# A change to a kernel

A Trainium2 kernel in raw Bass. Each change is traced through the code before it is run; then its result is given, and at the end why.

## The inputs

From the reference program:

~~~python
D_MODEL = 1024
BATCH = 1
SEQ = 256
DEPTH = 1
N_META = 16
POOL_WIDTH = D_MODEL // 2
POOL_WINDOWS = (2, 4, 8, 16)
POOL_GROUP = POOL_WIDTH // len(POOL_WINDOWS)
N_HEADS = 8
HEAD_DIM = 64
ATTN_WIDTH = N_HEADS * HEAD_DIM
Q_BLOCK = 128
RMS_EPS = 1e-6
IN_SIZES = (POOL_WIDTH, POOL_WIDTH, ATTN_WIDTH, ATTN_WIDTH, ATTN_WIDTH, ATTN_WIDTH, N_HEADS, D_MODEL, D_MODEL)
N_IN = 2 * POOL_WIDTH + 4 * ATTN_WIDTH + N_HEADS + 2 * D_MODEL
DEPTH_2 = 2
CHUNK = 64
EPS = 1e-6
N_A_LAYERS = DEPTH_2 // 2
N_B_LAYERS = DEPTH_2 - N_A_LAYERS
A_HEADS = 6
A_HEAD_DIM = 128
A_WIDTH = A_HEADS * A_HEAD_DIM
CONV_K = 4
B_HEADS = 6
QK_NOPE = 128
QK_ROPE = 64
V_HEAD = 128
Q_LORA = 256
KV_LORA = 256
B_WIDTH = B_HEADS * V_HEAD
ROPE_THETA = 10000.0
N_MEM = 256
MEM_HEADS = 4
MEM_HEAD_DIM = 64
MEM_WIDTH = MEM_HEADS * MEM_HEAD_DIM
D_FF = 2816
MIX_WIDTH = A_WIDTH + MEM_WIDTH
A_IN = 4 * A_WIDTH + 2 * A_HEADS + MEM_WIDTH
B_IN = Q_LORA + MEM_WIDTH
_drawn_inputs = setup_inputs
def setup_inputs(seed=0):
    out = dict(first_inputs(seed))
    for name, value in second_inputs(seed + 1).items():
        if name != "x":
            out[name + "_2"] = value
    return out
def setup_inputs(seed=0):
    import zlib
    import numpy as np
    out = dict(_drawn_inputs(seed))
    spreads = {}
    factors = {'norm_g': 4.756,
     'ffn1_norm_2': 4.481,
     'mix_norm_2': 3.507,
     'ffn2_norm_2': 5.605,
     'mem_norm_2': 8.0,
     'a_out_norm_2': 5.469,
     'b_q_norm_2': 8.0,
     'kv_in_norm_2': 8.0,
     'kv_lat_norm_2': 8.0,
     'final_norm_2': 2.814}
    for name, (base, spread) in spreads.items():
        noise = np.random.default_rng([zlib.crc32(name.encode()), seed]).standard_normal(out[name].shape)
        drawn = base * np.exp(spread * noise) if base else spread * noise
        out[name] = __import__('jax').numpy.asarray(drawn.astype(out[name].dtype))
    for name, factor in factors.items():
        out[name] = (out[name] * factor).astype(out[name].dtype)
    return out
~~~

## The kernel

This version passes the check below. Parts that the changes do not touch are left out, as marked.

~~~python
from contextlib import ExitStack
import numpy as np
import concourse.bass as bass
from concourse import mybir
F32 = mybir.dt.float32
F32R = mybir.dt.float32r
I32 = mybir.dt.int32
ALU = mybir.AluOpType
ACT = mybir.ActivationFunctionType
AX = mybir.AxisListType
P = 128
D = 1024
KC = D // P
SEQ = 256
META = 16
TOK = META + SEQ
X_ROW = TOK + 48
# ... lines 18 to 20 left out
DH, DK = 6, 128
# ... lines 22 to 45 left out
RING = 4
UNIT = 11 * P
# ... lines 48 to 87 left out
K_ID = 0
# ... lines 89 to 106 left out
def kind(a):
# ... lines 108 to 112 left out
def program(nc, dram, out):
    with ExitStack() as ctx:
        def place(name, at, shape, dtype=F32):
            return (nc.alloc_sbuf_tensor_at(name, list(shape), dtype, offset=at),
                    (at + int(np.prod(shape[1:])) * 4 + 31) // 32 * 32)
        x, at = place("x", (nc.sbuf_base + 31) // 32 * 32, [P, KC, SEQ])
        xs, _ = place("xs", at + 32, [P, KC, 2, SEQ], F32R)
        xs_hi, xs_lo = xs[:, :, 0], xs[:, :, 1]
        at_raw = at + 4 * 2 * KC * TOK
        xg, at = place("xg", at_raw - 32 - 4 * 2 * KC * X_ROW, [P, 2, KC, X_ROW], F32R)
        xg_hi, xg_lo = xg[:, 0, :, 0:TOK], xg[:, 1, :, 0:TOK]
        assert at <= at_raw
        raw, at = place("raw", at_raw, [P, RAW, 2, UNIT])
        w_hi, at = place("w_hi", at, [P, RING, UNIT], F32R)
        w_lo, at = place("w_lo", at, [P, RING, UNIT], F32R)
        acc, at = place("acc", at, [P, TOK])
        sq, at = place("sq", at, [P, 2, TOK])
        root, at = place("root", at, [P, TOK])
        rstd, at = place("rstd", at, [P, TOK])
# ... lines 132 to 137 stand in the diff
        cos, at = place("cos", at, [P, SEQ])
        sin, at = place("sin", at, [P, SEQ])
        small, at = place("small", at, [P, 96])
        free0 = at
        h_both, at = place("h_both", free0, [P, 2, FT, SEQ], F32R)
        h_hi, h_lo = h_both[:, 0], h_both[:, 1]
        mix_end = at
        gate_n, at = place("gate_n", at, [P, 2, SEQ])
        gate_s, at = place("gate_s", at, [P, 2, SEQ])
        hid, at_kv = place("hid", at, [P, 2, SEQ])
        xk_hi, at = place("xk_hi", at_kv, [P, KC, SEQ], F32R)
        xk_lo, at = place("xk_lo", at, [P, KC, SEQ], F32R)
        assert at <= nc.sbuf_usable_end
        c_kv, at = place("c_kv", free0 + 10 * 4 * SEQ, [P, 2, SEQ])
        c_hi, at = place("c_hi", at, [P, 2, SEQ], F32R)
        c_lo, at = place("c_lo", at, [P, 2, SEQ], F32R)
        rot_k, at = place("rot_k", at, [P, 2, SEQ])
        k_nope, at = place("k_nope", at_kv, [P, 6, SEQ])
        k_rope, at = place("k_rope", at, [P, 2, SEQ])
        v_mla, at = place("v_mla", at, [P, 2, 6 * P])
        v_pad_b, at = place("v_pad_b", at, [P, 2, 2, 192])
        assert at <= nc.sbuf_usable_end
        final, _ = place("final", at_kv, [P, 2, D])
        qz, at_k1 = place("qz", free0, [P, 8, SEQ])
# ... lines 162 to 168 stand in the diff
        turns4, _ = place("turns4", at, [P, 4, SEQ])
        z_pool, at_u = place("z_pool", at_z, [P, 4, SEQ])
        u1, at = place("u1", at_u, [P, 4, TOK])
# ... lines 172 to 174 left out
        y1, at = place("y1", at_y, [P, 4, SEQ])
        assert at <= nc.sbuf_usable_end
        x0, at = place("x0", at_g, [P, KC, TOK])
        wf = par[:, 0:184]
        wf_hi, at = place("wf_hi", at, [P, 184], F32R)
        wf_lo, at = place("wf_lo", at, [P, 184], F32R)
        assert at <= at_m
        s1, at = place("s1", at_g, [P, 8, N_MASK1])
        pool_tmp, at = place("pool_tmp", at, [P, 2, TOK])
        assert at <= at_m
        sq_in, _ = place("sq_in", at_m, [P, KC, TOK])
        cb, at = place("cb", at_m, [P, 8, TOK])
        assert at <= nc.sbuf_usable_end
        lf, at = place("lf", at_z, [8, SEQ + META])
        lf2, at = place("lf2", at, [8, SEQ + META])
        c8, at = place("c8", at, [8, TOK])
        assert at <= at_u
        pos, at = place("pos", at_u, [P, SEQ], I32)
        ang, at = place("ang", at, [P, SEQ])
        turn, at = place("turn", at, [P, SEQ])
        assert at <= at_u + 4 * 4 * TOK
        pool_hi, at = place("pool_hi", free0, [P, 4, SEQ], F32R)
        pool_lo, at = place("pool_lo", at, [P, 4, SEQ], F32R)
        assert at <= at_k1
        y_hi, at = place("y_hi", at_u, [P, 8, SEQ], F32R)
        assert at <= at_g
        y_lo, at = place("y_lo", at_k1, [P, 8, SEQ], F32R)
        mem_hi, at = place("mem_hi", at_g, [P, KC, SEQ], F32R)
        mem_lo, at = place("mem_lo", at, [P, KC, SEQ], F32R)
        gated, at = place("gated", at_z, [P, 2, 512])
        merged, at = place("merged", at_y, [P, 2, SEQ])
        kqv, at = place("kqv", free0, [P, 18, SEQ])
        gate_a, at = place("gate_a", at, [P, DH, SEQ])
        qm_a, at_w = place("qm_a", at, [P, 2, SEQ])
        cx, at = place("cx", at_w, [P, 2, SEQ + 4])
        cy, at = place("cy", at, [P, 2, SEQ])
        csq, at_b = place("csq", at, [P, 4, SEQ])
        inv_x, at = place("inv_x", at_w, [P, GROUPS, 3, P])
        inv_c, at = place("inv_c", at, [P, GROUPS, 3, P])
# ... lines 214 to 218 left out
        sp1, at = place("sp1", at_s, [38, SEQ])
        sp2, at = place("sp2", at, [38, SEQ])
        om_a, _ = place("om_a", at_s, [P, 2, SEQ])
# ... lines 222 to 225 left out
        dec, at = place("dec", at_d, [P, DH, SEQ])
        at_n = at + DH * SEQ * 4
        inv_f, at = place("inv_f", at_d, [P, GROUPS, 3, P])
        inv_d, at = place("inv_d", at, [P, GROUPS, 3, P])
        d_t, at = place("d_t", at, [P, DH, 2, P])
        assert at <= at_n
        o_t, _ = place("o_t", at_d, [P, 2, DH, P])
        n_lo, at_a = place("n_lo", at_n, [P, DH, 2, P])
        state, at = place("state", at_n, [P, DH, P])
        vn0, at = place("vn0", at, [P, DH, P])
        a_t, at = place("a_t", at_a, [P, 2 * DH, P])
        assert at <= nc.sbuf_usable_end
        wba, at = place("wba", at_a, [P, 394])
        wba_hi, at = place("wba_hi", at, [P, 394], F32R)
        wba_lo, at = place("wba_lo", at, [P, 394], F32R)
# ... lines 241 to 243 left out
        triangles = [place(f"triangles{i}", tails[2 + i], [P, n, P])[0] for i, n in enumerate((3, 3, 2))]
        v_pad_a = [place(f"v_pad_a{i}", tails[5 + i], [P, 2, 192])[0] for i in range(2)]
        k_odd, at = place("k_odd", at_l, [P, 2, SEQ])
        assert at <= at_b
        cat_hi_a, at = place("cat_hi_a", free0, [P, 8, SEQ], F32R)
        cat_lo_a, at = place("cat_lo_a", at, [P, 8, SEQ], F32R)
        lat, at = place("lat", free0, [P, 2, SEQ])
        lat_hi, at = place("lat_hi", at, [P, 2, SEQ], F32R)
        lat_lo, at = place("lat_lo", at, [P, 2, SEQ], F32R)
        rot_s, at_s = place("rot_s", at, [P, 3, SEQ])
        qsq, _ = place("qsq", at, [P, 2, SEQ])
        cat_lo_b, at = place("cat_lo_b", at_s, [P, 8, SEQ], F32R)
        s_b, at = place("s_b", at, [P, 2, 512])
        pt_b, at = place("pt_b", at, [P, 512])
        qm_b, at = place("qm_b", at, [P, MEMH, SEQ])
        sq_b, _ = place("sq_b", at, [P, KC, SEQ])
        q_nope, at = place("q_nope", at, [P, 6, SEQ])
        q_rope, at = place("q_rope", at, [P, 3, SEQ])
        q_raw, _ = place("q_raw", at, [P, 3, SEQ])
        cat_hi_b, at = place("cat_hi_b", at, [P, 8, SEQ], F32R)
        assert at <= mix_end
        eps_c, one_c, half_c = small[:, 0:1], small[:, 1:2], small[:, 2:3]
# ... lines 266 to 271 stand in the diff
        sums = cols[:, 80:104].rearrange("p (c h) -> p c h", c=2)
        k_rate, k_root, kv_scale, k_neg, e_g, q_eps, o_sum = (
            cols[:, a:a + 12].rearrange("p (c h) -> p c h", c=2) for a in (104, 116, 128, 140, 152, 164, 208))
# ... lines 275 to 277 left out
        main = [ctx.enter_context(nc.psum_tensor(f"main{i}", [P, 512], F32)) for i in range(4)]
        side = [ctx.enter_context(nc.psum_tensor(f"side{i}", [P, 512], F32)) for i in range(4)]
        def sem(name):
            return ctx.enter_context(nc.semaphore(name))
# ... lines 282 to 284 left out
        evac = sem("evac")
# ... lines 286 to 291 left out
        xh_ready, xg_ready = sem("xh_ready"), sem("xg_ready")
# ... lines 293 to 296 left out
        ss_ready, root_ready, rstd_ready = sem("ss_ready"), sem("root_ready"), sem("rstd_ready")
        dve_chain, act_chain, pool_chain = sem("dve_chain"), sem("act_chain"), sem("pool_chain")
        consts_set = sem("consts_set")
        small_hi, small_lo, extra_done = sem("small_hi"), sem("small_lo"), sem("extra_done")
# ... lines 301 to 307 left out
        v_out, v_in, v_meta_ready = sem("v_out"), sem("v_in"), sem("v_meta_ready")
# ... lines 309 to 343 left out
        ident = const[:, K_ID:K_ID + P]
# ... lines 345 to 350 left out
        def piece(tensor, u, b, n=1):
            return tensor[:, u % RING, b * P:(b + n) * P]
# ... lines 353 to 368 left out
        def joined_halves(which, t, i=0):
# ... lines 370 to 382 left out
        def packed(g):
            return main[3 - 3 * g]
# ... lines 385 to 388 left out
        def final_bank(t, half):
            return (side[0], side[1], side[2], main[(FIRST_TILE["down_b2"] + 4) % 4])[2 * t + half]
# ... lines 391 to 394 left out
        def triangle(level):
            return triangles[(level - 1) // 3][:, (level - 1) % 3, :].unsqueeze(1).to_broadcast([P, 3, P])
        def level_mask(level):
            mask = const[:, K_LEV + level * P:K_LEV + (level + 1) * P] if level < LEVELS - 1 else triangles[2][:, 1, :]
            return mask.unsqueeze(1).to_broadcast([P, 3, P])
        rec = (main[1], main[2], main[3], main[0])
        def score_bank(a):
            if a == MEM_A:
                return rec[0]
# ... lines 404 to 410 stand in the diff
            def load(s, off=0, step=None):
                name, i = WHERE[s]
# ... lines 413 to 447 left out
        def _(act):
            local = [0]
            def link(ins):
                local[0] += 1
                ins.then_inc(act_chain, 1)
                act.wait_ge(act_chain, local[0])
            def split_hi(u, off=0):
# ... lines 455 to 460 left out
                act.activation(w_hi[:, u % RING, 0:n], raw[:, s % RAW, u % 2, 0:n],
                               ACT.Copy).then_inc(hi_ready, 1)
# ... lines 463 to 470 left out
            def scale_hi(dst, src, g):
                act.activation(dst, src, ACT.Copy, scale=g).then_inc(xh_ready, 1)
            def root_of(name, n, width=D):
                act.wait_ge(ss_ready, NORM[name] + 1)
                if NORM[name] > 0:
                    act.wait_ge(rstd_ready, NORM[name])
                act.activation(root[:, 0:n], side[3][:, 0:n], ACT.Sqrt, bias=eps_c,
                               scale=1.0 / width).then_inc(root_ready, 1)
            def exps(a):
# ... lines 480 to 484 left out
                for t, (c, n) in enumerate(parts):
                    i = 2 * (a % 2) + t
                    act.activation(buf[:, c:c + n], src[:, c:c + n], ACT.Exp, bias=neg_max[:, i:i + 1],
                                   scale=q_scale[:, t:t + 1] if kind(a) == "mla" else SCALE[kind(a)], accum_out=row_sum[:, i:i + 1]).then_inc(exp_ready, 1)
            def copy_pt(a):
                act.wait_ge(pt_ready, a + 1 if kind(a) == "forget" else a + 2)
# ... lines 491 to 493 left out
                act.activation(probs_t(a)[:, 0:n], side[1][:, 0:n], ACT.Copy).then_inc(pt_copied, 1)
# ... lines 495 to 499 left out
            for k in range(KC):
                act.wait_ge(x0_in[k // (KC // 2)], 16)
                scale_hi(xg_hi[:, k, :], x0[:, k, :], gain("in1", k))
                if k == 0:
                    act.activation(wf_hi[:, :], wf, ACT.Copy).then_inc(small_hi, 1)
            act.wait_ge(first_in, 16)
            for i in range(2):
                half = slice(i * KC * P // 2, (i + 1) * KC * P // 2)
                act.activation(w_hi[:, 0, half], raw[:, 0, 0, half], ACT.Copy).then_inc((half_hi, hi_ready)[i], 1)
# ... lines 509 to 515 left out
            for u in range(40):
# ... lines 517 to 524 left out
                if u == 11:
                    act.wait_ge(col_copied, 1)
                    act.wait_ge(v_cleared, 1)
                    for c, at_c in ((0, 0), (64, 128)):
                        ins = act.activation(v1[:, 0, :, at_c:at_c + 64], v_heads(t0 + 9)[:, :, c:c + 64], ACT.Copy,
                                             scale=rc1[:, 1:2])
                    ins.then_inc(v_copied, 1)
                if u == POOL_AT:
                    act.wait_ge(pool_taken, 4)
                    act.activation(y_hi[:, 0:4, :], y1[:, :, :], ACT.Copy).then_inc(y_hi_ready, 1)
# ... lines 535 to 540 stand in the diff
                    act.activation(lf2[:, :], lf2[:, :], ACT.Ln, bias=one_c[0:8, :]).then_inc(f_act, 1)
                if u == 10:
                    act.wait_ge(ang_ready, 1)
# ... lines 544 to 549 left out
                if u == 6:
                    act.wait_ge(c_out, 16)
                    act.dma_start(cb[:, :, :], c_row.rearrange("o n -> (o n)").partition_broadcast(P)
# ... lines 553 to 562 stand in the diff
                    act.wait_ge(scores_ready, 8)
                    act.dma_start(mem_x[:, :, :], dram["mem"]).then_inc(mem_in, 16)
                if u == 23:
                    act.wait_ge(pooled_ready, 4)
                    act.activation(pool_hi[:, :, :], pooled[:, :, :], ACT.Copy).then_inc(pool_hi_ready, 1)
# ... lines 568 to 573 left out
                if u == 27:
                    act.wait_ge(y_done, 1)
                    act.activation(y_hi[:, 4:8, :], y1[:, :, :], ACT.Copy).then_inc(y_hi_ready, 1)
# ... lines 577 to 587 left out
            for m in range(KC):
                act.wait_ge(sum_done, m + 1)
                act.activation(xs_hi[:, m, :], merged[:, m % 2, :], ACT.Copy).then_inc(merged_hi, 1)
# ... lines 591 to 615 left out
            def ffn(which):
# ... lines 617 to 624 left out
                def take_low(dst, n, i):
                    act.wait_ge(unit_used, u0 + n + 1 + i * 8)
                    act.activation(dst, main[(t0 + n) % 4][:, SEQ:2 * SEQ], ACT.Copy).then_inc(low_half, 1)
                def up(t, i=0):
# ... lines 629 to 645 left out
                    act.activation(h_hi[:, row, :], hid[:, t % 2, :], ACT.Copy).then_inc(h_hi_ready, 1)
# ... lines 647 to 663 left out
                else:
                    act.activation(root[:, 0:1], one_c, ACT.Sqrt, bias=eps_c)
                    for m in range(KC):
                        slot(u0 + 2 * m)
                        residual(m, FIRST_TILE["down_" + which], SQ0[then], then, 0, 0)
                        act.activation(scaled[:, m, :], x[:, m, :], ACT.Copy, scale=gain("end2", m)).then_inc(scaled_ready, 1)
# ... lines 670 to 679 left out
            act.activation(wba_hi[:, :], wba[:, :], ACT.Copy).then_inc(small_hi, 1)
# ... lines 681 to 688 left out
            for t in range(26):
# ... lines 690 to 708 left out
                if t == 5:
# ... lines 710 to 713 left out
                    act.activation(small[32:38, 30:31], par[32:38, C_ALOG:C_ALOG + 1], ACT.Exp).then_inc(ba_act, 1)
# ... lines 715 to 744 left out
                if t == 17:
                    act.wait_ge(csum, 12)
                    act.activation(k_odd[64:P, :, :], mem_k[64:P, 0, :, :], ACT.Copy).then_inc(k_moved, 1)
# ... lines 748 to 762 left out
            def copy_packed(g, level):
                act.wait_ge(first_ready, 2 * level - 1 + g)
                act.activation(inv_f[:, g, :, :], by_three(packed(g)), ACT.Copy).then_inc(f_copied, 1)
            for level in range(1, LEVELS):
                for g in range(GROUPS):
                    copy_packed(g, level)
                for g in range(GROUPS):
                    act.wait_ge(x_ready, 2 * level - 1 + g)
                    act.activation(inv_x[:, g, :, :], by_three(product(g)), ACT.Copy).then_inc(x_copied, 1)
# ... lines 772 to 774 left out
            def new_values(dst, j, seen):
                act.wait_ge(rec_pe, seen)
                act.activation(dst[:, 3 * j:3 * j + 3, :], rec[j][:, 0:3 * P], ACT.Copy).then_inc(rec_act, 1)
# ... lines 778 to 810 left out
            act.activation(cat_hi_a[:, 6:8, :], om_a[:, :, :], ACT.Copy).then_inc(cat_hi_ready, 1)
# ... lines 812 to 834 left out
            for t, tile in enumerate((FIRST_TILE["gu_b0"], FIRST_TILE["gu_b0_up"])):
# ... lines 836 to 841 left out
                if t == 1:
                    act.wait_ge(unit_used, first_unit("w_knope") + 1)
                    for h in range(2):
                        act.activation(k_nope[:, h, :], side[h][:, 0:SEQ], ACT.Copy).then_inc(k_taken, 1)
                act.wait_ge(hid_ready, f * FT + t + 1)
                act.activation(h_hi[:, t, :], hid[:, t, :], ACT.Copy).then_inc(h_hi_ready, 1)
                if t == 0:
                    act.wait_ge(lat_done, 2)
                    act.activation(c_hi[:, :, :], c_kv[:, :, :], ACT.Copy).then_inc(lat_hi_ready, 1)
            slot(first_unit("w_knope"))
            act.activation(k_nope[:, 2, :], side[2][:, 0:SEQ], ACT.Copy).then_inc(k_taken, 1)
# ... lines 853 to 855 left out
            act.activation(v_mla[:, 1, 0:512], side[0][:, :], ACT.Copy).then_inc(v_taken, 1)
            act.activation(v_mla[:, :, 512:768], side[1][:, :].rearrange("p (t n) -> p t n", t=2),
                           ACT.Copy).then_inc(v_taken, 1)
# ... lines 859 to 869 left out
            def cat_hi(k, done):
                act.wait_ge(heads_done, done)
                act.activation(cat_hi_b[:, k, :], side[2][:, SEQ:2 * SEQ], ACT.Copy).then_inc(cat_hi_ready, 1)
# ... lines 873 to 924 left out
            act.wait_ge(rstd_ready, NORM["end2"] + 1)
# ... lines 926 to 932 left out
        def _(dve):
            local = [0]
            def link(ins):
                local[0] += 1
                ins.then_inc(dve_chain, 1)
                dve.wait_ge(dve_chain, local[0])
            def low(dst, src, hi):
                return dve.tensor_tensor(dst, src, hi.bitcast(F32), ALU.subtract)
            def split_lo(u, off=0):
# ... lines 942 to 944 left out
                low(w_lo[:, u % RING, 0:n], raw[:, s % RAW, u % 2, 0:n],
                    w_hi[:, u % RING, 0:n]).then_inc(lo_ready, 1)
# ... lines 947 to 961 left out
            def scale_lo(dst, src, g, hi, c, off=0):
                dve.wait_ge(xh_ready, c + 1 + off)
                dve.scalar_tensor_tensor(dst, src, g, hi.bitcast(F32), ALU.mult, ALU.subtract)\
                   .then_inc(xg_ready, 1)
            def make_rstd(name, dst, n):
                dve.wait_ge(root_ready, NORM[name] + 1)
                dve.reciprocal(dst[:, 0:n], root[:, 0:n]).then_inc(rstd_ready, 1)
                dve.wait_ge(rstd_ready, NORM[name] + 1)
# ... lines 970 to 1011 left out
            dve.memset(small[:, 32:33], 0.0).then_inc(evac, 1)
# ... lines 1013 to 1017 left out
            for k in range(KC):
                dve.wait_ge(x0_in[k // (KC // 2)], 16)
                scale_lo(xg_lo[:, k, :], x0[:, k, :], gain("in1", k), xg_hi[:, k, :], k)
                if k == 0:
                    dve.wait_ge(small_hi, 1)
                    low(wf_lo[:, :], wf, wf_hi[:, :]).then_inc(small_lo, 1)
            for i in range(2):
                half = slice(i * KC * P // 2, (i + 1) * KC * P // 2)
                dve.wait_ge((half_hi, hi_ready)[i], 1)
                low(w_lo[:, 0, half], raw[:, 0, 0, half], w_hi[:, 0, half]).then_inc((half_lo, lo_ready)[i], 1)
# ... lines 1028 to 1033 left out
            dve.wait_ge(acc_done, 2)
            dve.wait_ge(warmed, 1)
            dve.tensor_tensor(acc[:, :], sq_in[:, 0, :], sq_in[:, 1, :], ALU.add).then_inc(acc_done, 1)
# ... lines 1037 to 1042 stand in the diff
                for s in dst.shape[1:]:
                    n *= s
                return dve.tensor_tensor(dst, main[t % 4][0:rows, c:c + n], scale, ALU.mult)
            for u in range(40):
# ... lines 1047 to 1057 left out
                if u == 4:
                    dve.wait_ge(f_act, 1)
                    dve.wait_ge(f_ready, 1)
                    link(dve.scalar_tensor_tensor(lf[:, :], lf[:, :], 0.0, lf2[:, :], ALU.min, ALU.subtract))
                    dve.wait_ge(const_in, 16)
                    link(dve.tensor_tensor_scan(c8[:, 0:P], ones[0:8, :], lf[:, 0:P], 0.0, ALU.mult, ALU.add))
                    link(dve.tensor_tensor_scan(c8[:, P:2 * P], ones[0:8, :], lf[:, P:2 * P], c8[:, P - 1:P],
                                                ALU.mult, ALU.add))
                    link(dve.tensor_tensor_scan(c8[:, 2 * P:TOK], ones[0:8, 0:TOK - 2 * P], lf[:, 2 * P:TOK],
                                                c8[:, 2 * P - 1:2 * P], ALU.mult, ALU.add))
# ... lines 1068 to 1079 stand in the diff
                        if c > 0:
                            dve.wait_ge(v_copied, 1)
                        dve.tensor_scalar(v1[:, 1, :, at_c:at_c + 64], v_heads(t0 + 10)[:, :, c:c + 64], rc1[:, 2:3], None,
# ... lines 1083 to 1091 left out
                if u < 4:
# ... lines 1093 to 1095 left out
                    for i, rows in enumerate((slice(0, 64), slice(64, P))):
                        ins = dve.tensor_tensor(qz[rows, 2 * u + i, :], main[(t0 + u) % 4][rows, 0:SEQ],
                                                rstd[rows, META:TOK], ALU.mult)
# ... lines 1099 to 1111 left out
                if u == 0:
                    dve.wait_ge(extra_done, 1)
                    dve.tensor_tensor(lf[:, :], side[2][0:8, 0:TOK], rstd[0:8, 0:TOK], ALU.mult).then_inc(lf_taken, 1)
# ... lines 1115 to 1159 left out
            for m in range(KC):
                scale_lo(mem_lo[:, m, :], mem_x[:, m, :], gain("mem", m), mem_hi[:, m, :], XG0["mem"] + m)
                unit_done(first_unit("w_out1") + m)
                dve.tensor_tensor(x[:, m, :], main[(t0 + m) % 4][:, 0:SEQ], x[:, m, :], ALU.add).then_inc(evac, 1)
# ... lines 1164 to 1175 left out
            for j in range(KC):
                layer, part = j // 4, j % 4
# ... lines 1178 to 1183 left out
                if part < 2:
                    unit_done(first_unit("w_memkv") + j)
                    taken(mem_k[:, layer, part, :], t0 + j, rstd_mem[:, :]).then_inc(evac, 1)
# ... lines 1187 to 1220 left out
            def ffn(which):
# ... lines 1222 to 1229 left out
                def both_halves(dst, n, i):
                    dve.wait_ge(low_half, halves + n + 1 + i * 8)
                    dve.tensor_tensor(dst, main[(t0 + n) % 4][:, 0:SEQ], dst, ALU.add).then_inc(evac, 1)
                    dve.wait_ge(evac, t0 + n + 1 + i * 8)
                    dve.tensor_tensor(dst, dst, rstd[:, 0:SEQ], ALU.mult).then_inc(normed, 1)
                def hidden(t, i=0):
# ... lines 1236 to 1244 left out
                    else:
                        taken(gate_n[:, t % 2, :], t0 + 2 * t, rstd[:, 0:SEQ]).then_inc(evac, 1)
# ... lines 1247 to 1253 left out
                    else:
                        taken(hid[:, t % 2, :], t0 + 2 * t + 1, rstd[:, 0:SEQ]).then_inc(evac, 1)
# ... lines 1256 to 1299 left out
                    residual(m, FIRST_TILE[name], then, 1.0, 0, 0, split if 0 < m < KC - 1 else None)
                slot(u0 + KC - 1)
            ffn("a1")
# ... lines 1303 to 1309 stand in the diff
                dve.wait_ge(decay_ready, h // 3 + 1)
                dve.wait_ge(gram, h + 1)
                for c in range(2):
# ... lines 1313 to 1316 left out
            def pack(g):
                dve.wait_ge(turned, g + 1)
                both = n_lo[:, heads_of(g), 0, :]
                dve.copy_predicated(both, causal.bitcast(I32).unsqueeze(1).to_broadcast([P, 3, P]),
                                    by_three(turn_bank(g))).then_inc(second_ready, 1)
                dve.wait_ge(second_ready, g + 1)
                link(dve.tensor_tensor(inv_c[:, g, :, :], both, level_mask(0), ALU.mult))
                dve.tensor_tensor(inv_c[:, g, :, :], inv_c[:, g, :, :], ident.unsqueeze(1).to_broadcast([P, 3, P]),
# ... lines 1325 to 1344 left out
            for t in range(25):
                if t == 3:
                    dve.wait_ge(extra_done, 2)
                    taken(ba[:, :], BA_TILE, rstd[0:38, 0:SEQ], 38).then_inc(evac, 1)
# ... lines 1349 to 1352 left out
                if t < 18:
                    if t >= 2:
                        dve.wait_ge(conv_done, t - 1)
                    taken(cx[:, t % 2, 3:3 + SEQ], in_tile(t), rstd[:, 0:SEQ]).then_inc(evac, 1)
                else:
                    taken(qm_a[:, t - 18, :] if t < 20 else gate_a[:, t - 20, :], in_tile(t),
                          rstd[:, 0:SEQ]).then_inc(evac, 1)
# ... lines 1360 to 1467 left out
            for j in range(2):
                heads = slice(3 * j, 3 * j + 3)
                dve.tensor_tensor(o_t[:, 1, heads, :], by_three(rec[2 + j]),
                                  o_inv[:, 1, heads].unsqueeze(2).to_broadcast([P, 3, P]), ALU.mult).then_inc(rec_dve, 1)
# ... lines 1472 to 1488 left out
            taken(gate_a[:, 5, :], in_tile(25), rstd[:, 0:SEQ]).then_inc(evac, 1)
# ... lines 1490 to 1500 left out
            taken(c_kv[:, 0, :], t0, rstd[:, 0:SEQ]).then_inc(evac, 1)
            unit_done(u0 + 1)
            taken(c_kv[:, 1, :], t0 + 1, rstd[:, 0:SEQ]).then_inc(evac, 1)
# ... lines 1504 to 1509 left out
            taken(rot_k[:, 0, :], t0, rstd[:, 0:SEQ]).then_inc(evac, 1)
            u0, f = first_unit("w_gu_b0"), FFNS.index("b1")
            for t, tile in enumerate((FIRST_TILE["gu_b0"], FIRST_TILE["gu_b0_up"])):
                unit_done(u0 + 2 * t)
                taken(gate_n[:, t, :], tile, rstd[:, 0:SEQ]).then_inc(evac, 1)
# ... lines 1515 to 1521 left out
                taken(hid[:, t, :], tile + 1, rstd[:, 0:SEQ]).then_inc(evac, 1)
# ... lines 1523 to 1538 left out
            for h in range(3):
                dve.tensor_copy(k_nope[:, 3 + h, :], main[(t0 + h) % 4][:, 0:SEQ]).then_inc(evac, 1)
# ... lines 1541 to 1550 left out
            dve.tensor_copy(v_mla[:, 0, 0:512], main[t0 % 4][:, :]).then_inc(evac, 1)
# ... lines 1552 to 1554 left out
            for j in range(2):
                unit_done(u0 + j)
                taken(lat[:, j, :], t0 + j, rstd[:, 0:SEQ]).then_inc(evac, 1)
# ... lines 1558 to 1662 left out
            dve.reciprocal(rstd[:, 0:2], root[:, 0:2]).then_inc(rstd_ready, 1)
            dve.wait_ge(rstd_ready, NORM["end2"] + 1)
# ... lines 1665 to 1669 left out
        def _(gp):
            done = 0
            def link(ins):
                nonlocal done
                done += 1
                ins.then_inc(pool_chain, 1)
                gp.wait_ge(pool_chain, done)
# ... lines 1677 to 1683 left out
            for dst, quarter in ((ang, 0.25), (turn, 0.0)):
# ... lines 1685 to 1688 left out
                for part in TWO_PI_PARTS:
                    link(gp.tensor_scalar(part_of, turns, part, None, ALU.mult))
                    link(gp.tensor_tensor(dst[:, :], src, part_of, ALU.subtract))
                    src = dst[:, :]
                link(gp.tensor_scalar(dst[:, :], dst[:, :], quarter * TWO_PI, PI_DOWN, ALU.add, ALU.min))
                gp.tensor_scalar(dst[:, :], dst[:, :], -PI_DOWN, None, ALU.max).then_inc(ang_ready, 1)
            def pool(g):
                gp.wait_ge(evac, FIRST_TILE["in1"] + 15 + g + 1)
                src = u1[:, g, :]
                for level in range(g + 1):
# ... lines 1699 to 1701 left out
                    link(gp.tensor_tensor(dst[:, first:TOK], src[:, first:TOK], src[:, first - back:TOK - back],
                                          ALU.add))
                    src = dst
                link(gp.tensor_scalar(pooled[:, g, :], src[:, META:TOK], 0.5 ** (g + 1), None, ALU.mult))
                gp.tensor_tensor(pooled[:, g, :], pooled[:, g, :], u1[:, g, META:TOK], ALU.subtract)\
                  .then_inc(pooled_ready, 1)
            def add_bias(a):
                for t, (c, n) in enumerate(((0, 144), (144, 272))):
                    ins = gp.tensor_tensor(s1[:, a, c:c + n], const[:, K_MASK1 + c:K_MASK1 + c + n],
                                           cb[:, a, 0:n], ALU.add)
                ins.then_inc(bias_ready, 1)
            gp.wait_ge(mask_in, 16)
# ... lines 1714 to 1722 stand in the diff
            pool(1)
            pool(2)
            pool(3)
            gp.wait_ge(probs_ready, 16)
            for t in range(2):
                ins = gp.tensor_copy(s_meta[:, t, :].rearrange("p (h n) -> p h n", h=8),
                                     s1[:, :, 144 * t:144 * t + META])
            ins.then_inc(s_meta_ready, 1)
            gp.wait_ge(consts_set, 3)
            half = half_c.to_broadcast([P, 12]).rearrange("p (c h) -> p c h", c=2)
# ... lines 1733 to 1742 left out
            def mask_attention(h):
                gp.wait_ge(n_ready, h + 1)
                gp.tensor_tensor(a_t[:, 2 * h:2 * h + 2, :], a_t[:, 2 * h:2 * h + 2, :],
                                 causal.unsqueeze(1).to_broadcast([P, 2, P]), ALU.mult).then_inc(a_masked, 1)
# ... lines 1747 to 1786 left out
            gp.tensor_tensor(q_scale, q_var_c, half_c.to_broadcast([P, 2]), ALU.pow).then_inc(q_scaled, 1)
        @block.tensor
        def _(pe):
# ... lines 1790 to 1810 left out
            def project_halves(u, bank, off=0, first=None):
                unit_begin(u, off)
                for k in range(KC):
                    if first is not None:
                        pe.wait_ge(xg_ready, first + k + 1)
# ... lines 1816 to 1945 left out
            for k in range(KC):
                pe.wait_ge(xg_ready, k + 1)
# ... lines 1948 to 1952 left out
            for u in range(40):
# ... lines 1954 to 1959 left out
                if u == POOL_AT:
                    pe.wait_ge(pool_split, 1)
                    for j in range(2):
                        unit_begin(first_unit("w_pool") + j)
                        for i in range(2):
                            g = 2 * j + i
                            ins = triple(pool_tile(g), piece(w_hi, first_unit("w_pool") + j, i),
                                         piece(w_lo, first_unit("w_pool") + j, i),
                                         pool_hi[:, g, :], pool_lo[:, g, :], True, True)
                        unit_end(ins)
                if 8 <= u < 12:
                    j = u - 8
                    if j == 0:
# ... lines 1973 to 1979 stand in the diff
                            ins = triple(main[(t0 + 8 + i) % 4][:, :], xg_hi[:, k, x_t], xg_lo[:, k, x_t],
                                         piece(w_hi, u, 4 * kk, 4), piece(w_lo, u, 4 * kk, 4),
                                         k == 0, k == KC - 1)
                    unit_end(ins)
                else:
                    first = 0 if 4 <= u < 8 or 16 <= u < 20 else META
# ... lines 1986 to 1989 left out
                    if u == 0:
                        pe.wait_ge(half_lo, 1)
                        for k in range(KC):
                            if k == KC // 2:
                                unit_begin(u)
                            ins = triple(bank[:, 0:SEQ], piece(w_hi, u, k), piece(w_lo, u, k),
                                         xg_hi[:, k, META:TOK], xg_lo[:, k, META:TOK], k == 0, k == KC - 1)
                        unit_end(ins)
# ... lines 1998 to 2006 stand in the diff
                    turn_probs(a - 1)
                if 0 <= a - 2 < MEM_A:
# ... lines 2009 to 2017 left out
            for m in range(KC):
                bank, u = bank_of(t0 + m), u0 + m
                unit_begin(u)
                for b in (4, 5, 6, 7, 0, 1, 2, 3):
                    if m == 0 and b == 0:
                        pe.wait_ge(y_split, 2)
                    ins = triple(bank[:, b // 4 * SEQ:(b // 4 + 1) * SEQ], piece(w_hi, u, b), piece(w_lo, u, b),
# ... lines 2025 to 2039 left out
            pe.wait_ge(rstd_ready, NORM["mem"] + 1)
# ... lines 2041 to 2045 left out
            for layer in range(2):
# ... lines 2047 to 2054 left out
                for j in range(2):
                    u = u0 + 4 * layer + 2 + j
                    unit_begin(u)
                    for i, bank in enumerate(banks):
                        for kk in range(4):
                            k, tok = 4 * j + kk, slice(i * P, (i + 1) * P)
# ... lines 2061 to 2345 left out
            for k in range(2):
                unit_begin(u0 + k)
                for dst, half, b, n in ((first_rows[:, :], 0, 0, 4), (side[0][:, :], 1, 0, 4),
                                        (side[1][:, 0:SEQ], 0, 4, 2), (side[1][:, SEQ:2 * SEQ], 1, 4, 2)):
                    tok = slice(half * P, (half + 1) * P)
# ... lines 2351 to 2538 left out
    for which, gu, down in (("a1", v["ffn1_w_gu_2"][0], v["ffn1_w_down_2"][0]),
                            ("a2", v["ffn2_w_gu_2"][0], v["ffn2_w_down_2"][0]),
                            ("b1", v["ffn1_w_gu_2"][1], v["ffn1_w_down_2"][1]),
                            ("b2", v["ffn2_w_gu_2"][1], v["ffn2_w_down_2"][1])):
# ... lines 2543 to 2618 left out
~~~

## The check

Each version is built for the chip and then run in the instruction-level simulator with its race detector on. The run must end, and the outputs must be finite and agree with the reference within bounds. A version can fail by a data race, a semaphore race, a deadlock, NaN or inf, wrong values, a read of memory that it has not written, or a refusal by the build. The simulator fills memory that was never written with NaN and refuses most reads of bytes that still belong to an earlier tile.

## Change 1, to the kernel above

~~~diff
--- before.py
+++ after.py
@@ -132,6 +132,7 @@
         rstd_mem, at = place("rstd_mem", at, [P, SEQ])
         par, at = place("par", at, [P, N_PARAM])
         const, at = place("const", at, [P, N_CONST])
+        x_meta, _ = place("x_meta", at, [P, KC, 2 * META], F32R)
         mem_k, at = place("mem_k", at, [P, 2, 2, SEQ])
         mem_v, at = place("mem_v", at, [P, 2, 2, SEQ])
         scaled, _ = place("scaled", at - 4 * 4 * 2 * SEQ, [P, KC, SEQ])
@@ -162,7 +163,7 @@
         k1, at = place("k1", at_k1, [P, 4, TOK])
         v1, at = place("v1", at, [P, 2, 4, 192])
         v_meta, at = place("v_meta", at, [P, 512])
-        v_turn, at = place("v_turn", at, [P, 64])
+        v_turn, at = place("v_turn", at, [P, 2, 64])
         s_meta, at = place("s_meta", at, [P, 2, P])
         pt1, at = place("pt1", at, [P, 640])
         z_attn, at_z = place("z_attn", at, [P, 4, SEQ])
@@ -266,6 +267,7 @@
         rc1, rcm = small[:, 4:7], small[:, 8:10]
         row_max, neg_max = small[:, 12:16], small[:, 16:20]
         row_sum, row_inv = small[:, 20:24], small[:, 24:28]
+        rstd_meta = small[:, 64:64 + 2 * META]
         q_var_c, q_scale, q_neg = small[:, 40:42], small[:, 42:44], small[:, 44:46]
         ba_col = cols[:, 0:76].rearrange("p (c r) -> p c r", c=2)
         b_col, g_col = ba_col[:, :, 0:6], ba_col[:, :, 32:38]
@@ -404,7 +406,7 @@
             return side[3] if a >= MEM_A and a % 2 else side[0]
         c_row = nc.dram_tensor("c_row", (1, 8 * TOK), F32, kind="Internal").ap()
         delta_rows = nc.dram_tensor("delta_rows", (DH, SEQ), F32, kind="Internal").ap()
-        v_rows = nc.dram_tensor("v_rows", (META, 512), F32, kind="Internal").ap()
+        v_rows = nc.dram_tensor("v_rows", (2 * META, 512), F32, kind="Internal").ap()
         block = ctx.enter_context(nc.Block())
         @block.sync
         def _(sp):
@@ -535,6 +537,10 @@
                 if 0 <= a - 1 < MEM_A:
                     copy_pt(a - 1)
                 if u == 2:
+                    act.wait_ge(xg_ready, KC)
+                    for i, part in enumerate((xg_hi, xg_lo)):
+                        act.activation(x_meta[:, :, i * META:(i + 1) * META], part[:, :, 0:META], ACT.Copy)\
+                           .then_inc(small_hi, 1)
                     act.wait_ge(f_ready, 1)
                     link(act.activation(lf2[:, :], lf[:, :], ACT.Abs))
                     link(act.activation(lf2[:, :], lf2[:, :], ACT.Exp, scale=-1.0))
@@ -553,10 +559,12 @@
                                   .rearrange("p (h n) -> p h n", h=8)).then_inc(c_in, 16)
                 if u == 12:
                     act.wait_ge(evac, t0 + 9)
-                    act.dma_start(v_rows, v_meta[0:META, :]).then_inc(v_out, 16)
+                    act.dma_start(v_rows, v_meta[0:2 * META, :]).then_inc(v_out, 16)
                 if u == 15:
                     act.wait_ge(v_out, 16)
-                    act.dma_start(v_turn[:, :], v_rows.rearrange("j (h n) -> h j n", h=8)).then_inc(v_in, 16)
+                    for i in range(2):
+                        act.dma_start(v_turn[:, i, :], v_rows[i * META:(i + 1) * META, :]
+                                      .rearrange("j (h n) -> h j n", h=8)).then_inc(v_in, 16)
                 if u == 22:
                     act.wait_ge(pt_ready, 9)
                     act.activation(pt1[:, 384:640], side[1][:, 0:256], ACT.Copy).then_inc(pt_copied, 1)
@@ -1037,6 +1045,8 @@
             for u in range(3, 6):
                 split_lo(u)
             make_rstd("in1", rstd, TOK)
+            link(dve.tensor_copy(rstd_meta.rearrange("p (i j) -> p i j", i=2),
+                                 rstd[:, 0:META].unsqueeze(1).to_broadcast([P, 2, META])))
             t0 = FIRST_TILE["in1"]
             def taken(dst, t, scale, rows=P, c=0):
                 n = 1
@@ -1068,12 +1078,12 @@
                     dve.tensor_scalar(c8[:, :], c8[:, :], -float(HD1) ** 0.5, None, ALU.mult).then_inc(c_ready, 1)
                 if u == 6:
                     dve.wait_ge(col_ready, 1)
-                    dve.tensor_copy(rc1[0:META, 0:1], side[0][0:META, 0:1])
+                    dve.tensor_copy(rc1[0:2 * META, 0:1], side[0][0:2 * META, 0:1])
                     dve.tensor_copy(rc1[:, 1:3], side[0][:, 1:3]).then_inc(col_copied, 1)
                 if u == 11:
                     unit_done(u)
                     dve.wait_ge(col_copied, 1)
-                    dve.tensor_scalar(v_meta[0:META, :], main[(t0 + 8) % 4][0:META, :], rc1[0:META, 0:1], None,
+                    dve.tensor_scalar(v_meta[0:2 * META, :], main[(t0 + 8) % 4][0:2 * META, :], rc1[0:2 * META, 0:1], None,
                                       ALU.mult).then_inc(evac, 1)
                     dve.wait_ge(v_cleared, 1)
                     for c, at_c in ((0, 0), (64, 128)):
@@ -1303,7 +1313,7 @@
             u0 = first_unit("w_in_a")
             make_rstd("mix_a", rstd, SEQ)
             link(dve.memset(cx[:, :, 0:3], 0.0))
-            dve.wait_ge(small_hi, 2)
+            dve.wait_ge(small_hi, 4)
             low(wba_lo[:, :], wba[:, :], wba_hi[:, :]).then_inc(small_lo, 1)
             def grams(h):
                 bank = gram_bank(h)
@@ -1714,9 +1724,10 @@
             gp.wait_ge(c_in, 16)
             for a in range(MEM_A):
                 add_bias(a)
-            gp.wait_ge(v_in, 16)
+            gp.wait_ge(v_in, 2 * 16)
+            link(gp.tensor_tensor(v_turn[:, 0, :], v_turn[:, 0, :], v_turn[:, 1, :], ALU.add))
             gp.tensor_tensor(v_meta[:, :].rearrange("p (h n) -> p h n", h=8),
-                             v_turn[:, :].unsqueeze(1).to_broadcast([P, 8, 64]),
+                             v_turn[:, 0, :].unsqueeze(1).to_broadcast([P, 8, 64]),
                              const[:, K_BLK:K_BLK + 8].unsqueeze(2).to_broadcast([P, 8, 64]),
                              ALU.mult).then_inc(v_meta_ready, 1)
             pool(0)
@@ -1973,7 +1984,14 @@
                         for i in range(3):
                             bank_of(t0 + 8 + i)
                     unit_begin(u)
-                    for i, tok in enumerate((0, META, META + P)):
+                    if j == 0:
+                        pe.wait_ge(small_hi, 3)
+                    meta_rows = main[(t0 + 8) % 4][0:2 * META, :]
+                    for kk in range(2):
+                        k = 2 * j + kk
+                        pe.matmul(meta_rows, x_meta[:, k, :], piece(w_hi, u, 4 * kk, 4), start=k == 0, stop=False)
+                        pe.matmul(meta_rows, x_meta[:, k, :], piece(w_lo, u, 4 * kk, 4), start=False, stop=k == KC - 1)
+                    for i, tok in ((1, META), (2, META + P)):
                         for kk in range(2):
                             k = 2 * j + kk
                             x_t = slice(tok, tok + P)
@@ -1998,9 +2016,10 @@
                     else:
                         project(in1_unit(u), bank[:, 0:TOK - first], xg_hi[:, :, first:TOK], xg_lo[:, :, first:TOK])
                 if u == 4:
-                    pe.wait_ge(rstd_ready, 1)
-                    for j, (tok, n) in enumerate(((0, META), (META, P), (META + P, P))):
-                        ins = pe.matmul(side[0][0:n, j:j + 1], rstd[:, tok:tok + n], ident[:, 0:1],
+                    pe.wait_ge(evac, t0 + 1)
+                    pe.matmul(side[0][0:2 * META, 0:1], rstd_meta, ident[:, 0:1], start=True, stop=True)
+                    for j, tok in ((1, META), (2, META + P)):
+                        ins = pe.matmul(side[0][:, j:j + 1], rstd[:, tok:tok + P], ident[:, 0:1],
                                         start=True, stop=True)
                     ins.then_inc(col_ready, 1)
                 if 0 <= a - 1 < MEM_A:
~~~

### Trace

1. Hunks in order.
- `x_meta` [P, KC, 32] F32R, placed at the start of `mem_k` without moving `at`.
- `v_turn` grows from [P, 64] to [P, 2, 64], 256 bytes more.
- `rstd_meta` names `small[:, 64:96]`.
- `v_rows` grows to 32 rows.
- ACT u == 2: waits `xg_ready` at 8, makes two copies into `x_meta`, and adds 2 to `small_hi`.
- ACT u == 12 and 15: stores 32 rows, then two loads add 32 to `v_in`.
- DVE: linked copy of `rstd` into `rstd_meta`; column copy and `v_meta` product over 32 rows; later wait on `small_hi` becomes 4.
- Pool: `v_in` wait 32, a linked add of the two halves of `v_turn`.
- PE u 8..11: meta rows get their own matmuls into `main[(t0 + 8) % 4][0:32, :]`.
- PE u == 4: wait becomes `evac >= t0 + 1`; column 0 of `side[0]` covers 32 rows.

2. Does `x_meta` collide with `mem_k`? It takes 8*32*4 = 1024 bytes, and `mem_k` takes 2*2*256*4 = 4096. `scaled` starts at `at - 8192`, the same byte, and is written only in the last FFN branch. The printed writes of `mem_k` are `taken(mem_k[:, layer, part, :], ...)` after `unit_done(first_unit("w_memkv") + j)`. PE issues those units after units 8..11, and the Trainium skill states that matmuls start and complete in program order. The last `x_meta` read is therefore ordered before that write.

3. Who writes `x_meta` before PE reads it? ACT copies `part[:, :, 0:META]`, shape [P, 8, 16], to columns 0:16 from `xg_hi` and 16:32 from `xg_lo`. `act.wait_ge(xg_ready, KC)` needs the eight `scale_lo` increments, each issued after its `xh_ready`, so both halves are complete. Those increments come from the DVE prologue, before any unit loop, so ACT at u == 2 cannot wait on itself. All 32 columns are filled. The source is already F32R, so copying it into F32R adds no meaningful rounding; both operands are in SBUF and ACT may use them.

4. Count `small_hi`: `wf_hi` gives 1, the two copies give 2 and 3, `wba_hi` gives 4. All come from ACT in its order. DVE's prologue waits 1. PE waits 3 at j == 0, which needs both copies. DVE waits 4 before `low(wba_lo...)`. Could 4 arrive earlier than `wba_hi`? No printed increment beyond these four exists. For this wait PE at u == 8 needs only ACT's u == 2, so no cycle appears.

5. Run the PE meta accumulation. For j = 0, kk = 0: k = 0, start is true on the `w_hi` product, then the `w_lo` product adds. For j = 0, kk = 1: k = 1, both add. For j = 2: k = 4 and 5. For j = 3, kk = 1: k = 7, stop is true on the `w_lo` product. There is one start for the group. Tiles t0+9 and t0+10 start in other banks modulo 4, so do their starts clear these bits? The zero region is a single bank, so they do not. Rows 0:32 form exactly one quadrant. Shapes are stationary [128, 32], moving [128, 512], output [32, 512], one full bank. Rows 0..15 hold hi*(Whi+Wlo), and rows 16..31 hold lo*(Whi+Wlo); their sum is the product with the lo*lo term included. The loop over `(1, META), (2, META + P)` keeps the old token ranges with `main[(t0+9)%4]` and `main[(t0+10)%4]`. `bank_of(t0 + 8 + i)` still guards all three banks, and `unit_end(ins)` takes the last matmul, issued after the meta ones.

6. Rows 32..127 of that bank are no longer written for this tile. Does a reader want them? DVE reads `main[(t0 + 8) % 4][0:2 * META, :]`, 32 rows only. The next group in the bank starts with its own start flag. Closed.

7. Does `evac >= t0 + 1` prove that `rstd_meta` is ready? DVE order is `make_rstd("in1")`, which waits on its own `rstd_ready`, then the linked copy with its `dve_chain` wait, then tile t0's `ins` increment. But `dve.memset(small[:, 32:33], 0.0).then_inc(evac, 1)` also raises `evac`; could the value t0 + 1 come early? The scale is fixed by `act.wait_ge(evac, t0 + 9)` for tile t0+8 and by Pool's `FIRST_TILE["in1"] + 15 + g + 1` for tile t0+15+g: the count after tile t is t + 1, so that memset is counted inside t0. Value t0 + 1 therefore means tile t0 was evacuated, after the linked copy. DVE's u == 0 evacuation depends on PE's unit 0, not on u == 4, so no deadlock. The removed `rstd_ready` wait is covered, since `rstd` precedes the same increment.

8. Column matmul: stationary `rstd_meta` [128, 32], moving `ident[:, 0:1]`, output `side[0][0:32, 0:1]`. Row m becomes rstd[0, m mod 16], because the copy broadcasts 16 columns over i = 0, 1. The token columns use all 128 rows as before. The increment of `col_ready` is on the last of three matmuls, which complete in order. DVE then fills `rc1[0:32, 0:1]`, and `col_copied` with its wait precedes the product at u == 11. Nothing reads an unwritten `rc1` row.

9. Is `small[:, 64:96]` free? Width is 96, so it is inside the tensor. Printed uses are columns 0..46. `cols` reaches column 220, so it cannot be a slice of `small` alone. Other uses would stand in omitted lines; none is printed.

10. DRAM trip. `v_meta[0:32, :]` is written by DVE as tile t0+8, `evac >= t0 + 9` precedes the store, and `v_out` 16 precedes both loads. Load i reads rows 16i..16i+15 as [8, 16, 64], 128 rows of 64, into `v_turn[:, i, :]`, 128 partitions with a contiguous last dim. Both use `v_in`; the Trainium skill warns that two DMAs sharing a semaphore confuse partial counts. Pool waits for 2 * 16 = 32, the full total, so both have landed.

11. Pool's add writes `v_turn[:, 0, :]` under `link`, whose wait makes it visible before the broadcast product. All operands are in SBUF, legal for Pool. Partition 16h + j receives hi plus lo for head h, meta row j, already scaled by rstd: the old value. The overwrite of `v_meta` follows the store, through `v_out`, the loads and `v_in`.

12. Space: everything after `v_turn` in this chain moves by 256 bytes. Most inner asserts are relative (`at_u`, `at_g`, `at_m`). The end limit depends on lines left out, so the total cannot be formed. Overlays at `tails[...]` also depend on omitted lines; the growth is small.

13. Weighing: the counts, shapes and values agree. The riskiest new access is PE's read of `rstd_meta`, closed by `pe.wait_ge(evac, t0 + 1)` after the linked DVE copy; next is `x_meta`, closed by `pe.wait_ge(small_hi, 3)`. What remains uncertain is the 256-byte shift and unseen uses of `small`. The forecast is a pass.

Verdict before the run: it passes the check (chance of passing: 84 in 100).

### Result

The version passed the check. It also gave the right result on a Trainium2 chip.

## Why change 1 passed

A near version was refused by the build:

~~~text
AssertionError: matmul: the stationary operand (lhsT) lowers to [[272, 128], [0, 2], [1, 16]], which must be a [K, M] pattern with exactly one free dimension (got 3 dims including the partition dim); slice or rearrange lhsT so its free dims merge (the compiler back end: "RHS AP can only have one free dimension")
  line 2627, in kernel: program(nc, dram, out)
  line 1791, in program: @block.tensor
  line 2011, in _: pe.matmul(side[0][0:2 * META, 0:1], rstd[:, 0:META].unsqueeze(1).to_broadcast([P, 2, META]),
~~~

From that version to this one:

~~~diff
--- before.py
+++ after.py
@@ -133,4 +133,5 @@
         par, at = place("par", at, [P, N_PARAM])
         const, at = place("const", at, [P, N_CONST])
+        x_meta, _ = place("x_meta", at, [P, KC, 2 * META], F32R)
         mem_k, at = place("mem_k", at, [P, 2, 2, SEQ])
         mem_v, at = place("mem_v", at, [P, 2, 2, SEQ])
@@ -267,4 +268,5 @@
         row_max, neg_max = small[:, 12:16], small[:, 16:20]
         row_sum, row_inv = small[:, 20:24], small[:, 24:28]
+        rstd_meta = small[:, 64:64 + 2 * META]
         q_var_c, q_scale, q_neg = small[:, 40:42], small[:, 42:44], small[:, 44:46]
         ba_col = cols[:, 0:76].rearrange("p (c r) -> p c r", c=2)
@@ -536,4 +538,8 @@
                     copy_pt(a - 1)
                 if u == 2:
+                    act.wait_ge(xg_ready, KC)
+                    for i, part in enumerate((xg_hi, xg_lo)):
+                        act.activation(x_meta[:, :, i * META:(i + 1) * META], part[:, :, 0:META], ACT.Copy)\
+                           .then_inc(small_hi, 1)
                     act.wait_ge(f_ready, 1)
                     link(act.activation(lf2[:, :], lf[:, :], ACT.Abs))
@@ -1040,4 +1046,6 @@
                 split_lo(u)
             make_rstd("in1", rstd, TOK)
+            link(dve.tensor_copy(rstd_meta.rearrange("p (i j) -> p i j", i=2),
+                                 rstd[:, 0:META].unsqueeze(1).to_broadcast([P, 2, META])))
             t0 = FIRST_TILE["in1"]
             def taken(dst, t, scale, rows=P, c=0):
@@ -1306,5 +1314,5 @@
             make_rstd("mix_a", rstd, SEQ)
             link(dve.memset(cx[:, :, 0:3], 0.0))
-            dve.wait_ge(small_hi, 2)
+            dve.wait_ge(small_hi, 4)
             low(wba_lo[:, :], wba[:, :], wba_hi[:, :]).then_inc(small_lo, 1)
             def grams(h):
@@ -1977,10 +1985,11 @@
                             bank_of(t0 + 8 + i)
                     unit_begin(u)
+                    if j == 0:
+                        pe.wait_ge(small_hi, 3)
                     meta_rows = main[(t0 + 8) % 4][0:2 * META, :]
                     for kk in range(2):
                         k = 2 * j + kk
-                        both = xg[:, :, k, 0:META]
-                        pe.matmul(meta_rows, both, piece(w_hi, u, 4 * kk, 4), start=k == 0, stop=False)
-                        pe.matmul(meta_rows, both, piece(w_lo, u, 4 * kk, 4), start=False, stop=k == KC - 1)
+                        pe.matmul(meta_rows, x_meta[:, k, :], piece(w_hi, u, 4 * kk, 4), start=k == 0, stop=False)
+                        pe.matmul(meta_rows, x_meta[:, k, :], piece(w_lo, u, 4 * kk, 4), start=False, stop=k == KC - 1)
                     for i, tok in ((1, META), (2, META + P)):
                         for kk in range(2):
@@ -2008,7 +2017,6 @@
                         project(in1_unit(u), bank[:, 0:TOK - first], xg_hi[:, :, first:TOK], xg_lo[:, :, first:TOK])
                 if u == 4:
-                    pe.wait_ge(rstd_ready, 1)
-                    pe.matmul(side[0][0:2 * META, 0:1], rstd[:, 0:META].unsqueeze(1).to_broadcast([P, 2, META]),
-                              ident[:, 0:1], start=True, stop=True)
+                    pe.wait_ge(evac, t0 + 1)
+                    pe.matmul(side[0][0:2 * META, 0:1], rstd_meta, ident[:, 0:1], start=True, stop=True)
                     for j, tok in ((1, META), (2, META + P)):
                         ins = pe.matmul(side[0][:, j:j + 1], rstd[:, tok:tok + P], ident[:, 0:1],
~~~

The easiest place to break was the form of the new 32-column stationary operands. The deciding rule comes from the message: `lhsT` must be a [K, M] pattern with exactly one free dimension.

The near version passed `rstd[:, 0:META].unsqueeze(1).to_broadcast([P, 2, META])`. It lowers to `[[272, 128], [0, 2], [1, 16]]`: step 0 over two copies cannot merge with 16 elements of step 1. Here DVE first writes those 32 values side by side into `rstd_meta`, and PE reads `small[:, 64:64 + 2 * META]`, a single run.

The near version's `both = xg[:, :, k, 0:META]` likely breaks the same rule: its two halves lie KC * X_ROW = 8 * 320 = 2560 elements apart. The message stops at u == 4, so that refusal was not run. `x_meta[:, k, :]` is one run of 32.

The staging copies need ordering. `pe.wait_ge(small_hi, 3)` follows one `wf_hi` increment and two copy increments. `pe.wait_ge(evac, t0 + 1)` follows tile t0's evacuation, which DVE issues after the linked copy. The later DVE wait rises to 4, so it still means that `wba_hi` is written.

The trace in hindsight. Steps 3, 4 and 7 closed the ordering of the staging copies. Step 5 listed "stationary [128, 32]" and step 8 "stationary `rstd_meta` [128, 32]", but neither tested the number of free dimensions, the rule on which the near version was refused.
Step 9 is false in "Printed uses are columns 0..46": `small[:, 44:46]` ends at column 45. The printed slices of `cols` end at column 219: 208 + 12 ends there.
Step 7 inferred the value of t0 from other waits, since `FIRST_TILE` is left out. Steps 9 and 12 rested on left-out uses of `small`, the `tails` and the end total. The build and simulator pass, with the right result on the chip, settles these doubts for this version.

To carry over. When a matmul's stationary operand joins two slices or repeats one, write out its lowered pattern and check that the free dimensions merge into one; if they are staged through a copy instead, check the wait between that copy and the matmul.
